# A change to a kernel

A Trainium2 kernel in Tile for eight cores. Each change is traced through the code before it is run; then its result is given, and at the end why.

## The inputs

From the reference program:

~~~python
D_MODEL = 2048
BATCH = 1
SEQ = 256
DEPTH = 2
D_CONV = D_MODEL // 2
CONV_WIDTH = 31
D_POOL = D_MODEL // 2
POOL_WINDOWS = (2, 4, 8, 16)
POOL_GROUP = D_POOL // len(POOL_WINDOWS)
D_SHORT = D_MODEL
SHORT_WIDTH = 3
D_FF = -(-8 * D_MODEL // (3 * 256)) * 256
N_EVEN = (DEPTH + 1) // 2
N_ODD = DEPTH // 2
EPS = 1e-6
kernel_name = 'hybrid_conformer_pool_shortconv_block'
_drawn_inputs = setup_float32
def setup_float32(seed: int = 0) -> dict:
    key = jax.random.key(0)
    ks = jax.random.split(key, 20)
    d = D_MODEL
    x = jax.random.normal(ks[0], (BATCH, SEQ, d), jnp.float32)
    mix_norm_e = 1.0 + 0.02 * jax.random.normal(ks[1], (N_EVEN, d), jnp.float32)
    w_in_e = _normal(ks[2], (N_EVEN, d, 2 * D_CONV + D_POOL), d)
    conv_w_e = _normal(ks[3], (N_EVEN, CONV_WIDTH, D_CONV), CONV_WIDTH)
    conv_b_e = 0.02 * jax.random.normal(ks[4], (N_EVEN, D_CONV), jnp.float32)
    ln_g_e = 1.0 + 0.02 * jax.random.normal(ks[5], (N_EVEN, D_CONV), jnp.float32)
    ln_b_e = 0.02 * jax.random.normal(ks[6], (N_EVEN, D_CONV), jnp.float32)
    w_pool_e = _normal(ks[7], (N_EVEN, len(POOL_WINDOWS), POOL_GROUP, POOL_GROUP), POOL_GROUP)
    pool_scale_e = 1.0 + 0.02 * jax.random.normal(ks[8], (N_EVEN, D_POOL), jnp.float32)
    w_out_e = _normal(ks[9], (N_EVEN, D_CONV + D_POOL, d), D_CONV + D_POOL)
    mix_norm_o = 1.0 + 0.02 * jax.random.normal(ks[10], (N_ODD, d), jnp.float32)
    w_in_o = _normal(ks[11], (N_ODD, d, 3 * D_SHORT), d)
    conv_w_o = _normal(ks[12], (N_ODD, SHORT_WIDTH, D_SHORT), SHORT_WIDTH)
    w_out_o = _normal(ks[13], (N_ODD, D_SHORT, d), D_SHORT)
    ffn_norm = 1.0 + 0.02 * jax.random.normal(ks[14], (DEPTH, d), jnp.float32)
    w_gate = _normal(ks[15], (DEPTH, d, D_FF), d)
    w_up = _normal(ks[16], (DEPTH, d, D_FF), d)
    w_down = _normal(ks[17], (DEPTH, D_FF, d), D_FF)
    final_norm = 1.0 + 0.02 * jax.random.normal(ks[18], (d,), jnp.float32)
    return {'x': x, 'mix_norm_e': mix_norm_e, 'w_in_e': w_in_e, 'conv_w_e': conv_w_e,
            'conv_b_e': conv_b_e, 'ln_g_e': ln_g_e, 'ln_b_e': ln_b_e, 'w_pool_e': w_pool_e,
            'pool_scale_e': pool_scale_e, 'w_out_e': w_out_e, 'mix_norm_o': mix_norm_o,
            'w_in_o': w_in_o, 'conv_w_o': conv_w_o, 'w_out_o': w_out_o, 'ffn_norm': ffn_norm,
            'w_gate': w_gate, 'w_up': w_up, 'w_down': w_down, 'final_norm': final_norm}
def setup_float32(seed=0):
    import zlib
    import numpy as np
    out = dict(_drawn_inputs(seed))
    spreads = {}
    factors = {'mix_norm_e': 2.921,
     'ln_g_e': 19.951,
     'ln_b_e': 21.259,
     'pool_scale_e': 4.055,
     'mix_norm_o': 2.696,
     'ffn_norm': 2.831,
     'final_norm': 8.082,
     'conv_b_e': 4.981}
    for name, (base, spread) in spreads.items():
        noise = np.random.default_rng([zlib.crc32(name.encode()), seed]).standard_normal(out[name].shape)
        drawn = base * np.exp(spread * noise) if base else spread * noise
        out[name] = __import__('jax').numpy.asarray(drawn.astype(out[name].dtype))
    for name, factor in factors.items():
        out[name] = (out[name] * factor).astype(out[name].dtype)
    return out
def setup_inputs():
    return {k: jnp.asarray(v).astype(jnp.bfloat16) for k, v in setup_float32(0).items()}
~~~

## The kernel

This version passes the check below. Parts that the changes do not touch are left out, as marked.

~~~python
import numpy as np
import concourse.bass as bass
from concourse import mybir
from concourse.libnrt import PhysicalAddress, get_dma_mask_from_physical, logical_to_physical_core_id
BF = mybir.dt.bfloat16
F32 = mybir.dt.float32
ALU = mybir.AluOpType
ACT = mybir.ActivationFunctionType
S8 = ("core_a", "core_b", "hbm")
P8 = ("core_b", "hbm", "core_a")
T = 128
EPS = 1e-6
def input_shard_spec():
    return {
        "x": (None, None, "core_a"),
        "mix_norm_e": (None, "core_a"),
        "w_in_e": (None, "core_a", None),
        "conv_w_e": (None, None, P8),
        "conv_b_e": (None, P8),
        "ln_g_e": (None, P8),
        "ln_b_e": (None, P8),
        "w_pool_e": (None, ("core_b", "hbm"), None, "core_a"),
# ... lines 23 to 33 left out
def _bands():
    t = np.arange(256)
    out = np.zeros((8, 128, 2, 256), np.float32)
    for r in range(8):
        w = (2, 4, 8, 16)[r % 4]
        cnt = np.minimum(t + 1, w).astype(np.float32)
        src, dst = t[:, None], t[None, :]
        b = ((src <= dst) & (src > dst - w)) / cnt[None, :] - (src == dst)
        out[r] = b.reshape(2, 128, 256).transpose(1, 0, 2)
    return out
def kernel(tc, ins, outs):
# ... lines 45 to 53 left out
    def rsqrt(pool, y, x, shape):
        t = pool.tile(shape, F32, name=f"rsq{shape[1]}")
        nc.vector.tensor_scalar(y.bitcast(I32), x.bitcast(I32), -0.5, float(0x5F376908), op0=ALU.mult, op1=ALU.add)
        for c in (1.5008789, 1.5000006):
            nc.vector.scalar_tensor_tensor(t[:], y, -0.5, y, op0=ALU.mult, op1=ALU.mult)
            nc.vector.tensor_tensor(t[:], t[:], x, op=ALU.mult)
            nc.vector.scalar_tensor_tensor(y, t[:], c, y, op0=ALU.add, op1=ALU.mult)
    loads = []
    window = [1 << 20]
    def wload(o, i, after=None):
        ins_ = nc.sync.dma_start(out=o, in_=i)
        if after is not None:
            tc.add_manual_dep(
                ins_.ins,
                after.ins.name,
                mybir.DependencyInfo(mybir.DependencyClass.Sync, mybir.DependencyReason.DATA),
                reason="hold weight loads behind an exchange",
            )
        size = 2 * int(np.prod(o.shape))
        ahead = size
        for prev, psize in reversed(loads):
            ahead += psize
            if ahead > window[0] + psize:
                tc.add_manual_dep(
                    ins_.ins,
                    prev.ins.name,
                    mybir.DependencyInfo(mybir.DependencyClass.Sync, mybir.DependencyReason.DATA),
                    reason="pace weight loads",
                )
                break
        loads.append((ins_, size))
        return ins_
    with (
        tc.sbuf_pool(name="keep", bufs=1) as keep,
        tc.sbuf_pool(name="tmp", bufs=2) as tmp,
        tc.psum_pool(name="psA", bufs=4) as psA,
        tc.psum_pool(name="psB", bufs=2) as psB,
        tc.psum_pool(name="psC", bufs=2) as psC,
    ):
        ident = keep.tile([128, 128], BF, name="ident")
        identf = keep.tile([128, 128], F32, name="identf")
        ones = keep.tile([128, 128], BF, name="ones")
        onesf = keep.tile([128, 128], F32, name="onesf")
        colw = keep.tile([128, 2], BF, name="colw")
        mhalf = keep.tile([128, 1], F32, name="mhalf")
        epst = keep.tile([128, 1], F32, name="epst")
        spinw = keep.tile([128, 128], BF, name="spinw")
        warm = keep.tile([128, 1], F32, name="warm")
        vec1 = keep.tile([128, 8], F32, name="vec1")
        vrow1 = keep.tile([8, 128], BF, name="vrow1")
        junk2 = keep.tile([128, 2], F32, name="junk2")
        veca = keep.tile([128, 31], F32, name="veca")
        vrowa = keep.tile([31, 128], BF, name="vrowa")
        NV = 16
        vrow = keep.tile([NV, 128], BF, name="vrow")
        vec = keep.tile([128, NV], F32, name="vec")
        gfin = keep.tile([128, 256], BF, name="gfin")
        h = [keep.tile([128, 2, T], F32, name=f"h{s}") for s in range(2)]
        hg = [keep.tile([128, 2, T], F32, name=f"hg{s}") for s in range(2)]
        htok = [hg[s][:].rearrange("p j t -> p (j t)") for s in range(2)]
        statr = [keep.tile([128, 8, 3], F32, name=f"statr{s}") for s in range(2)]
        pr = [keep.tile([128, 8, T], BF, name=f"pr{s}") for s in range(2)]
        ar = [keep.tile([128, 8, T], BF, name=f"ar{s}") for s in range(2)]
        hr = [[keep.tile([128, 8, 2 * T], BF, name=f"hr0_{s}") for s in range(2)],
              [keep.tile([128, 8, 2 * T + 2], BF, name=f"hr1_{s}") for s in range(2)]]
        hr.append(hr[0])
        sr = [[keep.tile([128, T], BF, name=f"sr{l}_{s}") for s in range(2)] for l in range(3)]
        fsr = [keep.tile([128, 8, 2], F32, name=f"fsr{s}") for s in range(2)]
        g0r = [keep.tile([128, 8, 3 * T], BF, name=f"g0r{s}") for s in range(2)]
        g1r = [keep.tile([128, 8, 2 * T], BF, name=f"g1r{s}") for s in range(2)]
        ghr = [keep.tile([128, 4, T], BF, name=f"ghr{s}") for s in range(2)]
        yr = [[pr[s], ar[s]] for s in range(2)]
        fr = hr[1]
        ssr = [keep.tile([128, 8, 1], F32, name=f"ssr{s}") for s in range(2)]
        swr = [keep.tile([128, 2 * T], BF, name="swr0"), keep.tile([128, 2 * T + 512], BF, name="swr1")]
        shared = [*ssr, *swr, *statr, *pr, *ar, *hr[0], *hr[1], *sr[0], *sr[1], *sr[2], *g0r, *g1r, *ghr, *fsr]
        gu0 = keep.tile([128, 16, 2, 384], BF, name="gu0")
        gu1 = keep.tile([128, 16, 2, 320], BF, name="gu1")
        wd = keep.tile([128, 8, 5, 256], BF, name="wd")
        wdh = keep.tile([128, 4, 256], BF, name="wdh")
        wo_e = keep.tile([128, 16, 256], BF, name="wo_e")
        sem_at = [0]
        NSEM = 34
        with tc.collective(
            replica_groups=[list(range(8))], shared_outs=[t[:] for t in shared], sems=NSEM
        ) as cc, tc.manual_schedule(engines={mybir.EngineType.PE, mybir.EngineType.Pool, mybir.EngineType.DVE, mybir.EngineType.Activation, mybir.EngineType.SP}):
            held = {}
            def swap(dst, src):
                sem = cc.sems[sem_at[0]]
                sem_at[0] += 1
                counts = set()
                for arm in tc.SwitchCoreId([mybir.EngineType.Pool], n=512):
                    to = PhysicalAddress.from_phys(
                        logical_to_physical_core_id(arm.logical ^ 4, arm.node_id_4, trn_type="TRN2"), node_id=arm.node_id_4
                    )
                    mask = get_dma_mask_from_physical(arm.pa.phys, to.phys)
                    cc.remote_dma(dst, src, remote_sem=sem, pid=to.pnc, routing_id=to.rid, dma_engine_mask=mask)
                    counts.add(bin(mask).count("1"))
                (n,) = counts
                cc.wait_inc(sem, n, acquire=[dst])
            def bcast(dst, src, pattern, hold=None, flush=True, **kw):
                key = hold if hold is not None else "one"
                if key not in held:
                    held[key] = [cc.sems[sem_at[0]], 0, []]
                    sem_at[0] += 1
                g = held[key]
                g[1] += cc.remote_dma_broadcast_einops(dst, src, remote_sem=g[0], repeat=pattern, **kw)
                g[2].append(dst)
                if flush:
                    cc.wait_inc(g[0], g[1], acquire=g[2])
                    del held[key]
            with tc.sbuf_pool(name="early", bufs=1) as early:
                xt = [early.tile([128, 1024], BF, name=f"xt{s}") for s in range(2)]
                xT = [early.tile([128, 8, T], BF, name=f"xT{s}") for s in range(2)]
                diag = early.tile([128, 31, 128], BF, name="diag")
                wgv = early.tile([128, 8, 2, 256], BF, name="wgv")
                wb = early.tile([128, 8, 256], BF, name="wb")
                wp = early.tile([128, 2, 128], BF, name="wp")
                band = early.tile([128, 2, 256], BF, name="band")
                aext = early.tile([128, 30 + 256], BF, name="aext")
                bt = [early.tile([128, 256], BF, name=f"bt{s}") for s in range(2)]
                x2 = ins["x"][0]
                win = ins["w_in_e"][0]
                def winsec(base):
                    return win[:, bass.ds((pid % 4) * 256 + base, 256)].rearrange("(k p) c -> p k c", p=128)
                sc, gp = nc.scalar, nc.gpsimd
                sc.dma_start(out=xt[0][:], in_=x2[0:128, :])
                sc.dma_start(out=ident[:], in_=ident_d[:])
                sc.dma_start(out=vrow1[:], in_=ins["mix_norm_e"][0].rearrange("(a b) -> a b", b=128))
                sc.dma_start(out=vrowa[:], in_=ins["conv_w_e"][0])
                nc.vector.memset(spinw[:], 0.0)
                nc.vector.memset(mhalf[:], -0.5)
                nc.vector.memset(epst[:], EPS)
                nc.vector.memset(warm[:], 0.0)
                half = v_pid // 4
                nc.vector.memset(junk2[:, bass.ds(half, 1)], 0.0)
                nc.vector.memset(junk2[:, bass.ds(1 - half, 1)], 0.0)
                sc.activation(warm[:], warm[:], ACT.Sigmoid)
                for k0 in (0, 4):
                    for i, base in enumerate((1024, 0)):
                        wload(wgv[:, k0:k0 + 4, i, :], winsec(base)[:, k0:k0 + 4, :])
                wload(xt[1][:], x2[128:256, :])
                window[0] = 704 << 10
                for k0 in (0, 4):
                    wload(wb[:, k0:k0 + 4, :], winsec(2048)[:, k0:k0 + 4, :])
                sy = nc.sync
                sy.dma_start(out=vrow[0:1, :], in_=ins["conv_b_e"][:])
                sy.dma_start(out=vrow[1:2, :], in_=ins["ln_g_e"][:])
                sy.dma_start(out=vrow[2:3, :], in_=ins["ln_b_e"][:])
                sy.dma_start(out=vrow[3:4, :], in_=ins["pool_scale_e"][:])
                sy.dma_start(out=vrow[4:8, :], in_=ins["ffn_norm"].rearrange("l (a b) -> (l a) b", b=128))
                sy.dma_start(out=vrow[8:10, :], in_=ins["mix_norm_o"][0].rearrange("(a b) -> a b", b=128))
                sy.dma_start(out=vrow[10:16, :], in_=ins["conv_w_o"][0].rearrange("k (a b) -> (k a) b", b=128))
                wload(band[:], bands[bass.ds(pid, 1)].rearrange("o p s t -> (o p) s t"))
                wload(wp[:], ins["w_pool_e"][0, 0].rearrange("(p i) c -> p i c", i=2))
                window[0] = 704 << 10
                woe = ins["w_out_e"][0].rearrange("(k p) c -> p k c", p=128)
                for k0 in (8, 12, 0, 4):
                    wload(wo_e[:, k0:k0 + 4, :], woe[:, k0:k0 + 4, :])
                KS = [*range(0, 16, 2), *range(1, 16, 2)]
                CHUNKS = ((0, 4), (4, 8), (8, 12), (12, 14), (14, 16))
                def kslice(k0, k1):
                    return slice(KS[k0], KS[k1 - 1] + 1, 2)
                def pieces(chunks):
                    return [(k, min(k + 2, k1)) for k0, k1 in chunks for k in range(k0, k1, 2)]
                def load_g0(l, chunks=CHUNKS, after=None):
                    g_ = ins["w_gate"][l].rearrange("(k p) c -> p k c", p=128)
                    u_ = ins["w_up"][l].rearrange("(k p) c -> p k c", p=128)
                    for k0, k1 in pieces(chunks):
                        ks = kslice(k0, k1)
                        wload(gu0[:, ks, 0, :], g_[:, ks, 0:384], after)
                        wload(gu0[:, ks, 1, :], u_[:, ks, 0:384], after)
                def load_g1(l, chunks, after=None):
                    g_ = ins["w_gate"][l].rearrange("(k p) c -> p k c", p=128)
                    u_ = ins["w_up"][l].rearrange("(k p) c -> p k c", p=128)
                    for k0, k1 in pieces(chunks):
                        ks = kslice(k0, k1)
                        wload(gu1[:, ks, 0, :], g_[:, ks, 384:704], after)
                        wload(gu1[:, ks, 1, :], u_[:, ks, 384:704], after)
                def load_d(l, after=None):
                    d_ = ins["w_down"][l]
                    dh = d_.rearrange("(r q) c -> r q c", q=704)[:, 640:704, :]
                    for a in range(4):
                        wload(wdh[:, a, :], dh[:, 16 * a:16 * a + 16, :], after)
                    for r in range(8):
                        if l == 1 and r == 5:
                            window[0] = 3 << 19
                        for t0, t1 in ((0, 3), (3, 5)):
                            wload(wd[:, r, t0:t1, :], d_[704 * r + 128 * t0:704 * r + 128 * t1, :].rearrange("(t p) c -> p t c", p=128), after)
                window[0] = 1 << 20
                load_g0(0, CHUNKS[:1])
                window[0] = 704 << 10
                load_g0(0, CHUNKS[1:])
                load_g1(0, CHUNKS)
                window[0] = 1 << 20
                load_d(0)
                window[0] = 704 << 10
                nc.gpsimd.memset(onesf[:], 1.0)
                nc.gpsimd.memset(ones[:], 1.0)
                nc.gpsimd.memset(aext[:, 0:30], 0.0)
                nc.gpsimd.memset(colw[:, 0:1], 1.0 / 1024)
                nc.gpsimd.memset(colw[:, 1:2], -1.0 / 1024)
                wps = psC.tile([128, 128], F32, name="wps", tag="C")
                def spin(n):
                    for _ in range(n):
                        nc.tensor.matmul(wps[:], spinw[:], spinw[:], start=True, stop=True)
                nc.tensor.matmul(wps[:, 0:64], spinw[:], spinw[:, bass.ds((pe_pid % 4) * 16, 64)], start=True, stop=True)
                spin(20)
                ssqs = [early.tile([128, 1], F32, name=f"ssq{s}") for s in range(2)]
                rcol = [None, None]
                rrow = [None, None]
                def xsq(s):
                    junk = tmp.tile([128, 1024], BF, name="junk")
                    nc.scalar.activation(junk[:], xt[s][:], ACT.Square, accum_out=ssqs[s][:])
                    bcast(ssr[s][:], ssqs[s][:], "R p f -> S p R f")
                def xtrans(s, px, k0, k1):
                    for k in range(k0, k1):
                        nc.tensor.transpose(px[:, k - k0, :], xt[s][:, 128 * k:128 * k + 128], ident[:])
                def xevac_v(s, px, at, k0, k1):
                    g_ = vec1[:, k0:k1].unsqueeze(2).to_broadcast([128, k1 - k0, T])
                    nc.vector.tensor_tensor(xT[s][:, k0:k1, :], px[:, k0 - at:k1 - at, :], g_, op=ALU.mult)
                def xevac_s(s, px, at, k0, k1):
                    for k in range(k0, k1):
                        nc.scalar.mul(xT[s][:, k, :], px[:, k - at, :], vec1[:, k:k + 1])
                def xpose(s):
                    pa_ = psA.tile([128, 6, T], BF, name="pxa", tag="A")
                    pb_ = psA.tile([128, 2, T], BF, name="pxb", tag="A")
                    xtrans(s, pa_, 0, 6)
                    xtrans(s, pb_, 6, 8)
                    xevac_v(s, pa_, 0, 0, 2)
                    xevac_v(s, pa_, 0, 2, 6)
                    xevac_s(s, pb_, 6, 6, 8)
                def rfac(s):
                    t_ = tmp.tile([128, 1], F32, name="rst")
                    nc.vector.reduce_sum(t_[:], ssr[s][:], axis=mybir.AxisListType.XY)
                    nc.vector.tensor_scalar(t_[:], t_[:], 1.0 / 8192, EPS, op0=ALU.mult, op1=ALU.add)
                    rcol[s] = early.tile([128, 1], F32, name=f"rcol{s}")
                    nc.gpsimd.tensor_tensor(rcol[s][:], t_[:], mhalf[:], op=ALU.pow)
                def rfac2(s):
                    dr = tmp.tile([128, 128], F32, name="dr")
                    nc.vector.tensor_scalar(dr[:], identf[:], rcol[s][:, 0:1], None, op0=ALU.mult)
                    pr_ = psC.tile([128, T], F32, name="prr", tag="C")
                    nc.tensor.matmul(pr_[:], onesf[:], dr[:], start=True, stop=True)
                    rrow[s] = early.tile([128, T], F32, name=f"rrow{s}")
                    nc.vector.tensor_copy(rrow[s][:], pr_[:])
                def diags(ks, eng):
                    for k in ks:
                        if eng is nc.scalar:
                            eng.mul(diag[:, k, :], ident[:], veca[:, k:k + 1])
                        else:
                            eng.tensor_scalar(diag[:, k, :], ident[:], veca[:, k:k + 1], None, op0=ALU.mult)
                def xown():
                    pxo = psC.tile([128, 2, 2, T], BF, name="pxo", tag="C")
                    for s in range(2):
                        for j in range(2):
                            nc.tensor.transpose(pxo[:, s, j, :], xt[s][:, bass.ds((pe_pid % 4) * 256 + 128 * j, 128)], ident[:])
                    for s in range(2):
                        nc.scalar.copy(h[s][:], pxo[:, s])
                def xgain():
                    for s in range(2):
                        for j in range(2):
                            nc.vector.tensor_scalar(hg[s][:, j, :], h[s][:, j, :], gv[:, j:j + 1], None, op0=ALU.mult)
                swp = [early.tile([128, 2 * T], BF, name="swp0"), early.tile([128, 2 * T + 512], BF, name="swp1")]
                def gateval(s, pgv):
                    for q in range(2):
                        for i in range(2):
                            for k in range(4 * q, 4 * q + 4):
                                for c in range(2):
                                    nc.tensor.matmul(pgv[:, c, i, :], wgv[:, k, i, 128 * c:128 * c + 128], xT[s][:, k, :], start=k == 0 and i == 0 and c == 0, stop=k == 7 and i == 1 and c == 1)
                def gv_send(s, pgv):
                    nc.vector.tensor_copy(swp[s][:, 0:2 * T], pgv[:, bass.ds(1 - half, 1)].rearrange("p o i t -> p (o i t)"))
                def gv_own(s, pgv):
                    o_ = tmp.tile([128, 2, T], F32, name="gvo")
                    nc.vector.tensor_copy(o_[:].rearrange("p i t -> p (i t)"), pgv[:, bass.ds(half, 1)].rearrange("p o i t -> p (o i t)"))
                    return o_
                def glu(s, o_):
                    sg = tmp.tile([128, T], F32, name="sg")
                    for i in range(2):
                        nc.vector.tensor_tensor(o_[:, i, :], o_[:, i, :], swr[s][:, T * i:T * i + T], op=ALU.add)
                        nc.vector.tensor_tensor(o_[:, i, :], o_[:, i, :], rrow[s][:], op=ALU.mult)
                        if i == 0:
                            nc.scalar.activation(sg[:], o_[:, 0, :], ACT.Sigmoid)
                    nc.vector.tensor_tensor(aext[:, 30 + T * s:30 + T * s + T], o_[:, 1, :], sg[:], op=ALU.mult)
                ac = [early.tile([128, T], F32, name=f"ac{s}") for s in range(2)]
                st = [[early.tile([128, T], BF, name=f"st{s}_{i}") for i in range(2)] for s in range(2)]
                lnv = [{} for s in range(2)]
                def conv(s, pc=None, k0=0, k1=31):
                    if pc is None:
                        pc = psC.tile([128, T], F32, name="pc", tag="C")
                    for k in range(k0, k1):
                        nc.tensor.matmul(pc[:], diag[:, k, :], aext[:, T * s + k:T * s + k + T], start=k == 0, stop=k == 30)
                    if k1 < 31:
                        return pc
                    nc.vector.tensor_scalar(st[s][0][:], pc[:], vec[:, 0:1], None, op0=ALU.add)
                    nc.scalar.activation(st[s][1][:], pc[:], ACT.Square, bias=vec[:, 0:1])
                    return pc
                def stats(s, pc):
                    pst = psC.tile([128, 3], F32, name="pst", tag="C")
                    nc.tensor.matmul(pst[:, 0:2], st[s][0][:], colw[:, 0:2], start=True, stop=True)
                    nc.tensor.matmul(pst[:, 2:3], st[s][1][:], colw[:, 0:1], start=True, stop=True)
                    scol = tmp.tile([128, 3], F32, name="scol")
                    nc.vector.tensor_copy(scol[:], pst[:])
                    bcast(statr[s][:], scol[:], "R p f -> S p R f")
                    nc.vector.tensor_scalar(ac[s][:], pc[:], vec[:, 0:1], None, op0=ALU.add)
                def b_proj(s):
                    pb = psB.tile([128, 256], F32, name="pb", tag="B")
                    for k in range(8):
                        nc.tensor.matmul(pb[:], xT[s][:, k, :], wb[:, k, :], start=k == 0, stop=k == 7)
                    nc.scalar.mul(swp[1][:, 2 * T + 256 * s:2 * T + 256 * s + 256], pb[:], rcol[s][:, 0:1])
                def b_sum(s):
                    b_ = slice(2 * T + 256 * s, 2 * T + 256 * s + 256)
                    nc.vector.tensor_tensor(bt[s][:], swp[1][:, b_], swr[1][:, b_], op=ALU.add)
                def pool_a(s):
                    pp = psB.tile([128, 2, T], F32, name="pp", tag="B")
                    for i in range(2):
                        for s2 in range(s + 1):
                            nc.tensor.matmul(pp[:, i, :], bt[s2][:, i::2], band[:, s2, T * s:T * s + T], start=s2 == 0, stop=s2 == s)
                    pl = tmp.tile([128, 2, T], BF, name="pl")
                    nc.scalar.copy(pl[:], pp[:])
                    return pl
                def pool_b(s, pl):
                    pq = psB.tile([128, T], F32, name="pq", tag="B")
                    for i in range(2):
                        nc.tensor.matmul(pq[:], wp[:, i, :], pl[:, i, :], start=i == 0, stop=i == 1)
                    po = tmp.tile([128, T], BF, name="po")
                    nc.scalar.mul(po[:], pq[:], vec[:, 3:4])
                    bcast(pr[s][:], po[:], "R p f -> S p R f")
                def ln_m(s):
                    m3 = tmp.tile([128, 3], F32, name="m3")
                    nc.vector.reduce_sum(m3[:], statr[s][:].rearrange("p r f -> p f r"), axis=mybir.AxisListType.X)
                    va = tmp.tile([128, 1], F32, name="va")
                    nc.vector.scalar_tensor_tensor(va[:], m3[:, 0:1], m3[:, 1:2], m3[:, 2:3], op0=ALU.mult, op1=ALU.add)
                    nc.vector.tensor_scalar(va[:], va[:], 0.0, EPS, op0=ALU.max, op1=ALU.add)
                    sd = tmp.tile([128, 1], F32, name="sd")
                    nc.gpsimd.tensor_tensor(sd[:], va[:], mhalf[:], op=ALU.pow)
                    return m3, sd
                def ln_d(m3, sd):
                    dl = tmp.tile([128, 2, 128], F32, name="dl")
                    nc.vector.tensor_scalar(dl[:, 0, :], identf[:], sd[:, 0:1], None, op0=ALU.mult)
                    nc.vector.tensor_scalar(dl[:, 1, :], identf[:], sd[:, 0:1], m3[:, 1:2], op0=ALU.mult, op1=ALU.mult)
                    return dl
                def ln_a(s, dl):
                    ps = psC.tile([128, 2 * T], F32, name="pls", tag="C")
                    xc = tmp.tile([128, T], F32, name="xc")
                    for i, op in enumerate((ALU.mult, ALU.add)):
                        nc.tensor.matmul(ps[:, T * i:T * i + T], onesf[:], dl[:, i, :], start=True, stop=True)
                    for i, op in enumerate((ALU.mult, ALU.add)):
                        nc.vector.tensor_tensor(xc[:], (ac[s] if i == 0 else xc)[:], ps[:, T * i:T * i + T], op=op)
                    return xc
                def ln_b(s, xc):
                    sg = tmp.tile([128, T], F32, name="sg2")
                    nc.scalar.activation(sg[:], xc[:], ACT.Sigmoid, scale=vec[:, 1:2], bias=vec[:, 2:3])
                    y = tmp.tile([128, T], F32, name="y")
                    nc.vector.tensor_scalar(y[:], xc[:], vec[:, 1:2], vec[:, 2:3], op0=ALU.mult, op1=ALU.add)
                    ao = tmp.tile([128, T], BF, name="ao")
                    nc.vector.tensor_tensor(ao[:], y[:], sg[:], op=ALU.mult)
                    bcast(ar[s][:], ao[:], "R p f -> S p R f")
                vps1 = psC.tile([128, 8], BF, name="vps1", tag="C")
                nc.tensor.transpose(vps1[:], vrow1[:], ident[0:8, 0:8])
                nc.vector.tensor_copy(vec1[:], vps1[:])
                xsq(0)
                xpose(0)
                vpsa = psC.tile([128, 31], BF, name="vpsa", tag="C")
                nc.tensor.transpose(vpsa[:], vrowa[:], ident[0:31, 0:31])
                nc.vector.tensor_copy(veca[:], vpsa[:])
                nc.gpsimd.tensor_copy(identf[:], ident[:])
                for t_ in (*sr[0], *sr[1], *sr[2]):
                    nc.gpsimd.memset(t_[:], 0.0)
                rfac(0)
                diags(range(0, 5), nc.vector)
                diags((7, 8, 10, 11), nc.scalar)
                diags((6, 9), nc.gpsimd)
                pgv0 = psB.tile([128, 2, 2, T], F32, name="pgv", tag="B")
                gateval(0, pgv0)
                rfac2(0)
                gv_send(0, pgv0)
                swap(swr[0][:], swp[0][:])
                own0 = gv_own(0, pgv0)
                xsq(1)
                xpose(1)
                diags((12, 15, 18, 21), nc.gpsimd)
                pgv1 = psB.tile([128, 2, 2, T], F32, name="pgv", tag="B")
                gateval(1, pgv1)
                glu(0, own0)
                diags((13, 16, 19, 22, 25, 28), nc.scalar)
                diags((5, 14, 17, 20, 23, 24, 26, 27, 29, 30), nc.vector)
                rfac(1)
                vps = psC.tile([128, NV], BF, name="vps", tag="C")
                nc.tensor.transpose(vps[:], vrow[:], ident[0:NV, 0:NV])
                nc.vector.tensor_copy(vec[:], vps[:])
                xown()
                pc0 = conv(0)
                stats(0, pc0)
                b_proj(0)
                gv_send(1, pgv1)
                b_proj(1)
                swap(swr[1][:], swp[1][:])
                sq2048 = float(np.sqrt(2048.0))
                gv = keep.tile([128, 6], F32, name="gv")
                nc.vector.tensor_scalar(gv[:], vec[:, 4:10], sq2048, None, op0=ALU.mult)
                own1 = gv_own(1, pgv1)
                rfac2(1)
                lnm0 = ln_m(0)
                lnd0 = ln_d(*lnm0)
                b_sum(0)
                pl0 = pool_a(0)
                xc0 = ln_a(0, lnd0)
                pool_b(0, pl0)
                ln_b(0, xc0)
                glu(1, own1)
                b_sum(1)
                xgain()
                GC = (0, 4, 2)
                sent = [None]
                def resid(s, po, l, split=False, mid=None):
                    hb = tmp.tile([128, 2, T], BF, name="hb")
                    for j in range(2):
                        p_ = po[j][:] if split else po[:, j, :]
                        sent[0] = nc.vector.scalar_tensor_tensor(hb[:, j, :], p_, gv[:, GC[l] + j:GC[l] + j + 1], hg[s][:, j, :], op0=ALU.mult, op1=ALU.add)
                        if split:
                            bcast(hr[l][s][:, :, T * j:T * j + T], hb[:, j, :], "R p f -> S p R f", hold=None if s == 0 else "hb", flush=s == 0 or j == 1)
                    if mid is not None:
                        mid()
                    if split:
                        for j in range(2):
                            nc.vector.tensor_tensor(h[s][:, j, :], h[s][:, j, :], po[j][:], op=ALU.add)
                    else:
                        bcast(hr[l][s][:, :, 0:2 * T], hb[:].rearrange("p j t -> p (j t)"), "R p f -> S p R f")
                        nc.vector.tensor_tensor(h[s][:], h[s][:], po[:], op=ALU.add)
                    hq = tmp.tile([128, 2, T], BF, name="hq", tag="hq")
                    nc.scalar.activation(hq[:], h[s][:], ACT.Square)
                    def send():
                        pss = psC.tile([128, T], F32, name="pss", tag="C")
                        for j in range(2):
                            nc.tensor.matmul(pss[:], ones[:], hq[:, j, :], start=j == 0, stop=j == 1)
                        srow = tmp.tile([1, 2 * T], BF, name="srow2")
                        nc.vector.tensor_copy(srow[:, 0:T], pss[0:1, :])
                        nc.vector.tensor_tensor(srow[:, T:2 * T], pss[0:1, :], srow[:, 0:T], op=ALU.subtract)
                        bcast(sr[l][s][0:16, :], srow[:], "R p (i f) -> S (i R p) f", sizes={"i": 2})
                        if l < 2:
                            for j in range(2):
                                nc.vector.tensor_scalar(hg[s][:, j, :], h[s][:, j, :], gv[:, GC[l + 1] + j:GC[l + 1] + j + 1], None, op0=ALU.mult)
                    return send
                def rnorm(l, s):
                    pr_ = psC.tile([128, T], F32, name="prn", tag="C")
                    nc.tensor.matmul(pr_[:], ones[:], sr[l][s][:], start=True, stop=True)
                    R = tmp.tile([128, T], F32, name="R")
                    vs = tmp.tile([128, T], F32, name="vs")
                    nc.vector.tensor_scalar(vs[:], pr_[:], 2048 * EPS, None, op0=ALU.add)
                    rsqrt(tmp, R[:], vs[:], [128, T])
                    return R
                def hk(l, s, k):
                    return hr[l][s][:, k // 2, T * (k % 2):T * (k % 2) + T]
                def bc3(R, n):
                    return R[:].unsqueeze(1).to_broadcast([128, n, T])
                def gu_group0(l, s, mid):
                    pg = psA.tile([128, 3, T], F32, name="pg0", tag="A")
                    pu = psA.tile([128, 3, T], F32, name="pu0", tag="A")
                    for q, (k0, k1) in enumerate(CHUNKS):
                        for i, ps in enumerate((pg, pu)):
                            for m in range(3):
                                for k in KS[k0:k1]:
                                    nc.tensor.matmul(ps[:, m, :], gu0[:, k, i, 128 * m:128 * m + 128], hk(l, s, k), start=k == 0 and m == 0, stop=k == 15 and m == 2)
                        for f in mid.get(q, ()):
                            f()
                    R = Rs[s]
                    gr = tmp.tile([128, 3, T], BF, name="gr")
                    nc.vector.tensor_tensor(gr[:], pg[:], bc3(R, 3), op=ALU.mult)
                    nc.scalar.activation(gr[:], gr[:], ACT.Silu)
                    ur = tmp.tile([128, 3, T], BF, name="ur")
# ... lines 524 to 526 left out
                def gu_group1(l, s, R, mid={}):
                    pg = psA.tile([128, 3, T], F32, name="pg1", tag="A")
                    pu = psA.tile([128, 2, T], F32, name="pu1", tag="A")
                    for q, (k0, k1) in enumerate(CHUNKS):
                        for i, ps in enumerate((pg, pu)):
                            for m in range(2):
                                for k in KS[k0:k1]:
                                    nc.tensor.matmul(ps[:, m, :], gu1[:, k, i, 128 * m:128 * m + 128], hk(l, s, k), start=k == 0 and m == 0, stop=i == 1 and k == 15 and m == 1)
                        for f in mid.get(q, ()):
                            f()
                    for k in range(16):
                        for i in range(2):
                            nc.tensor.matmul(pg[64 * i:64 * i + 64, 2, :], gu1[:, k, i, 256:320], hk(l, s, k), start=False, stop=k == 15)
                    ur = tmp.tile([128, 2, T], BF, name="ur1")
                    nc.vector.tensor_tensor(ur[:], pu[:], bc3(R, 2), op=ALU.mult)
                    gr = tmp.tile([128, 3, T], BF, name="gr1")
                    gh = tmp.tile([64, T], BF, name="gh")
                    uh = tmp.tile([64, T], BF, name="uh")
# ... lines 545 to 553 left out
                def ktiles(s):
                    g0 = [[(wd[:, r, t, :], g0r[s][:, r, T * t:T * t + T]) for t in range(3)] for r in range(8)]
                    g1 = [[(wd[:, r, 3 + t, :], g1r[s][:, r, T * t:T * t + T]) for t in range(2)] for r in range(8)]
                    if s == 0:
                        ks = [x for r in range(8) for x in g0[r] + g1[r]]
                    else:
                        ks = sum(g0, []) + sum(g1, [])
                    gh = [(wdh[:, a, :], ghr[s][:, a, :]) for a in range(4)]
                    return gh + ks if s == 0 else ks + gh
                Rs = [None, None]
                def mkR(l, s):
                    def f():
                        Rs[s] = rnorm(l, s)
                    return f
                def ffn_up(l, mid):
                    gu_group0(l, 0, mid)
                    gu_group0(l, 1, {1: [mkR(l, 1)]})
                    gu_group1(l, 0, Rs[0])
                    gu_group1(l, 1, Rs[1])
                pos = [[psA.tile([128, T], F32, name="poe0", tag="A") for _ in range(2)], None]
                po1 = None
                def wout_e(s, part, mid=None):
                    nonlocal po1
                    if pos[s] is None:
                        po1 = psB.tile([128, 2, T], F32, name="poe1", tag="B")
                        pos[s] = [po1[:, 0, :], po1[:, 1, :]]
                    for j in range(2):
                        if j == 1 and mid is not None:
                            mid()
                        for k in range(8):
                            if part == 0:
# ... lines 585 to 594 left out
                def mid1():
                    stats(1, pc1)
                mid1()
                pl1 = [pool_a(1)]
                snd0()
                ln1.append(ln_m(1))
                ln1.append(ln_d(*ln1[0]))
                def first():
                    pool_b(1, pl1[0])
                    ln_b(1, ln1[2])
                    nc.scalar.activation(warm[:], warm[:], ACT.Silu)
                snd1 = []
                def last():
                    wout_e(1, 1)
                    snd1.append(resid(1, po1, 0))
                gu_group0(0, 0, {1: [lambda: ln1.append(ln_a(1, ln1[1])), first, mkR(0, 0)], 3: [lambda: wout_e(1, 0)], 4: [last]})
            with tc.sbuf_pool(name="late", bufs=1, reuse_waits="tile") as late:
                wi = late.tile([128, 16, 3, 256], BF, name="wi")
                wo_o = late.tile([128, 16, 256], BF, name="wo_o")
                win_o = ins["w_in_o"][0]
                for sec in (1, 2, 0):
                    v_ = win_o[:, bass.ds(pid * 256 + 2048 * sec, 256)].rearrange("(k p) c -> p k c", p=128)
                    for q in range(4):
                        ks = slice(4 * q, 4 * q + 4)
                        wload(wi[:, ks, sec, :], v_[:, ks, :])
                woo = ins["w_out_o"][0].rearrange("(k p) c -> p k c", p=128)
                for q in range(4):
                    wload(wo_o[:, 4 * q:4 * q + 4, :], woo[:, 4 * q:4 * q + 4, :])
                gu_group1(0, 0, Rs[0], {1: [lambda: snd1[0]()]})
                gu_group0(0, 1, {2: [mkR(0, 1)]})
                gu_group1(0, 1, Rs[1])
                load_g0(1)
                snd = None
                for s in range(2):
                    po = psB.tile([128, 2, T], F32, name="pod", tag="B")
                    ks = ktiles(s)
                    for j in range(2):
                        for i, (w_, a_) in enumerate(ks):
                            nc.tensor.matmul(po[:, j, :], w_[:, 128 * j:128 * j + 128], a_, start=i == 0, stop=i == len(ks) - 1)
                        if j == 0 and snd is not None:
                            snd()
                    snd = resid(s, po, 1)
                cv = late.tile([128, 2, 2 + 256], F32, name="cv")
                nc.vector.memset(cv[:, :, 0:2], 0.0)
                def sec(s, n, js, ps, at=0):
                    for j in js:
                        for k in range(16):
                            nc.tensor.matmul(ps[:, j - at, :], wi[:, k, n, 128 * j:128 * j + 128], hk(1, s, k), start=k == 0, stop=k == 15)
                def conv_a(s, pv_, cr):
                    o0 = 2 + T * s
                    cys = []
                    for j in range(2):
                        nc.vector.tensor_tensor(cv[:, j, o0:o0 + T], pv_[j][:, 0, :], cr[:, j, :], op=ALU.mult)
                        cy = tmp.tile([128, T], F32, name="cy")
                        nc.scalar.mul(cy[:], cv[:, j, o0 - 2:o0 - 2 + T], vec[:, 10 + j:11 + j])
                        cys.append(cy)
                    return cys
                def conv_b(s, cys, R):
                    o0 = 2 + T * s
                    for tap in (1, 2):
                        for j, cy in enumerate(cys):
                            w_ = vec[:, 10 + 2 * tap + j:11 + 2 * tap + j]
                            nc.vector.scalar_tensor_tensor(cy[:], cv[:, j, o0 - 2 + tap:o0 - 2 + tap + T], w_, cy[:], op0=ALU.mult, op1=ALU.add)
                    for cy in cys:
                        nc.vector.tensor_tensor(cy[:], cy[:], R[:], op=ALU.mult)
                def wout_o(s, mid=None):
                    po = [psB.tile([128, T], F32, name="poo", tag="B") for _ in range(2)]
                    for j in range(2):
                        for k in range(16):
                            nc.tensor.matmul(po[j][:], wo_o[:, k, 128 * j:128 * j + 128], yr[s][k % 2][:, k // 2, :], start=k == 0, stop=k == 15)
                    return resid(s, po, 2, split=True, mid=mid)
                snd_o = [None, None]
                for s in range(2):
                    pcc = psA.tile([128, 2, T], F32, name="pcc", tag="A")
                    pv_ = [psA.tile([128, 1, T], F32, name="pvv", tag="A") for _ in range(2)]
                    sec(s, 1, (0,), pcc)
                    R = rnorm(1, s)
                    sec(s, 1, (1,), pcc)
                    R2 = tmp.tile([128, T], F32, name="R2")
                    nc.vector.tensor_tensor(R2[:], R[:], R[:], op=ALU.mult)
                    cr = tmp.tile([128, 2, T], F32, name="cr", tag="cr")
# ... lines 676 to 681 left out
                    if s == 1:
                        snd_o[0] = wout_o(0, lambda: conv_b(s, cy, R))
                    else:
                        conv_b(s, cy, R)
                    pb_ = [psA.tile([128, 1, T], F32, name="pbb0", tag="A"), psA.tile([128, 1, T], F32, name="pbb1", tag="A")]
                    yb = tmp.tile([128, 2, T], BF, name="yb")
# ... lines 688 to 691 left out
                def totok(s):
                    pt = psC.tile([128, 256], F32, name="pt", tag="C")
                    for j in range(2):
                        nc.tensor.transpose(pt[:, 128 * j:128 * j + 128], h[s][:, j, :], identf[:])
                    nc.scalar.copy(htok[s], pt[:])
# ... lines 697 to 701 left out
                def wout_1():
                    snd_o[1] = wout_o(1)
                ffn_up(2, {0: [snd_o[0]], 1: [wout_1], 2: [mkR(2, 0)], 3: [lambda: (snd_o[1](), totok(1))]})
                nc.scalar.activation(warm[:], warm[:], ACT.Sqrt)
                def finish(s, engs):
                    tot = tmp.tile([128, 1], F32, name="tot")
                    nc.vector.reduce_sum(tot[:], fsr[s][:], axis=mybir.AxisListType.XY)
                    nc.scalar.activation(tot[:], tot[:], ACT.Sqrt, scale=1.0 / 2048, bias=epst[:, 0:1])
                    tr = tmp.tile([128, 1], F32, name="tr")
# ... lines 711 to 718 left out
                for s in range(2):
                    ks = ktiles(s)
                    fs = tmp.tile([128, 2], F32, name="fs")
                    css = (slice(0, 128), slice(128, 256)) if s == 0 else (slice(0, 176), slice(176, 256))
                    pfs = [psB.tile([128, cs.stop - cs.start], F32, name="pf", tag="B") for cs in css]
                    parts = ((0, 34), (34, 44)) if s == 0 else ((0, 44),)
                    for k0, k1 in parts:
                        for c, cs in enumerate(css):
                            for i in range(k0, k1):
                                w_, a_ = ks[i]
                                nc.tensor.matmul(pfs[c][:], a_, w_[:, cs], start=i == 0, stop=i == len(ks) - 1)
# ... lines 730 to 735 left out
                            fin = tmp.tile([128, w], F32, name="fin", tag="cr")
                            nc.vector.tensor_tensor(fin[:], pf[:], htok[s][:, cs], op=ALU.add)
                            fq = tmp.tile([128, w], BF, name="fq", tag="hq")
                            nc.scalar.activation(fq[:], fin[:], ACT.Square, accum_out=fs[:, c:c + 1])
                            pay = tmp.tile([128, w], BF, name="pay")
# ... lines 741 to 746 left out
~~~

## The check

Each version is built for the chip and then run in the instruction-level simulator with its race detector on. The run must end, and the outputs must be finite and agree with the reference within bounds. A version can fail by a data race, a semaphore race, a deadlock, NaN or inf, wrong values, a read of memory that it has not written, or a refusal by the build. The simulator fills memory that was never written with NaN and refuses most reads of bytes that still belong to an earlier tile. Tile gives a tile its slot at its first write; tiles of one tag take their slots in the order in which the code first writes them, while other ready work may be reordered; a deadlock over slots is found when the kernel is built.

## Change 1, to the kernel above

~~~diff
--- before.py
+++ after.py
@@ -194,8 +194,6 @@
                         wload(wgv[:, k0:k0 + 4, i, :], winsec(base)[:, k0:k0 + 4, :])
                 wload(xt[1][:], x2[128:256, :])
                 window[0] = 704 << 10
-                for k0 in (0, 4):
-                    wload(wb[:, k0:k0 + 4, :], winsec(2048)[:, k0:k0 + 4, :])
                 sy = nc.sync
                 sy.dma_start(out=vrow[0:1, :], in_=ins["conv_b_e"][:])
                 sy.dma_start(out=vrow[1:2, :], in_=ins["ln_g_e"][:])
@@ -204,6 +202,8 @@
                 sy.dma_start(out=vrow[4:8, :], in_=ins["ffn_norm"].rearrange("l (a b) -> (l a) b", b=128))
                 sy.dma_start(out=vrow[8:10, :], in_=ins["mix_norm_o"][0].rearrange("(a b) -> a b", b=128))
                 sy.dma_start(out=vrow[10:16, :], in_=ins["conv_w_o"][0].rearrange("k (a b) -> (k a) b", b=128))
+                for k0 in (0, 4):
+                    wload(wb[:, k0:k0 + 4, :], winsec(2048)[:, k0:k0 + 4, :])
                 wload(band[:], bands[bass.ds(pid, 1)].rearrange("o p s t -> (o p) s t"))
                 wload(wp[:], ins["w_pool_e"][0, 0].rearrange("(p i) c -> p i c", i=2))
                 window[0] = 704 << 10
@@ -258,7 +258,7 @@
                     for _ in range(n):
                         nc.tensor.matmul(wps[:], spinw[:], spinw[:], start=True, stop=True)
                 nc.tensor.matmul(wps[:, 0:64], spinw[:], spinw[:, bass.ds((pe_pid % 4) * 16, 64)], start=True, stop=True)
-                spin(20)
+                spin(10)
                 ssqs = [early.tile([128, 1], F32, name=f"ssq{s}") for s in range(2)]
                 rcol = [None, None]
                 rrow = [None, None]
@@ -275,11 +275,13 @@
                 def xevac_s(s, px, at, k0, k1):
                     for k in range(k0, k1):
                         nc.scalar.mul(xT[s][:, k, :], px[:, k - at, :], vec1[:, k:k + 1])
-                def xpose(s):
+                def xpose(s, mid=None):
                     pa_ = psA.tile([128, 6, T], BF, name="pxa", tag="A")
                     pb_ = psA.tile([128, 2, T], BF, name="pxb", tag="A")
                     xtrans(s, pa_, 0, 6)
                     xtrans(s, pb_, 6, 8)
+                    if mid is not None:
+                        mid()
                     xevac_v(s, pa_, 0, 0, 2)
                     xevac_v(s, pa_, 0, 2, 6)
                     xevac_s(s, pb_, 6, 6, 8)
@@ -400,11 +402,13 @@
                     for i, op in enumerate((ALU.mult, ALU.add)):
                         nc.vector.tensor_tensor(xc[:], (ac[s] if i == 0 else xc)[:], ps[:, T * i:T * i + T], op=op)
                     return xc
-                def ln_b(s, xc):
+                def ln_b(s, xc, mid=None):
                     sg = tmp.tile([128, T], F32, name="sg2")
                     nc.scalar.activation(sg[:], xc[:], ACT.Sigmoid, scale=vec[:, 1:2], bias=vec[:, 2:3])
                     y = tmp.tile([128, T], F32, name="y")
                     nc.vector.tensor_scalar(y[:], xc[:], vec[:, 1:2], vec[:, 2:3], op0=ALU.mult, op1=ALU.add)
+                    if mid is not None:
+                        mid()
                     ao = tmp.tile([128, T], BF, name="ao")
                     nc.vector.tensor_tensor(ao[:], y[:], sg[:], op=ALU.mult)
                     bcast(ar[s][:], ao[:], "R p f -> S p R f")
@@ -425,12 +429,11 @@
                 diags((6, 9), nc.gpsimd)
                 pgv0 = psB.tile([128, 2, 2, T], F32, name="pgv", tag="B")
                 gateval(0, pgv0)
-                rfac2(0)
                 gv_send(0, pgv0)
                 swap(swr[0][:], swp[0][:])
+                xsq(1)
+                xpose(1, lambda: rfac2(0))
                 own0 = gv_own(0, pgv0)
-                xsq(1)
-                xpose(1)
                 diags((12, 15, 18, 21), nc.gpsimd)
                 pgv1 = psB.tile([128, 2, 2, T], F32, name="pgv", tag="B")
                 gateval(1, pgv1)
@@ -441,25 +444,27 @@
                 vps = psC.tile([128, NV], BF, name="vps", tag="C")
                 nc.tensor.transpose(vps[:], vrow[:], ident[0:NV, 0:NV])
                 nc.vector.tensor_copy(vec[:], vps[:])
-                xown()
+                gv_send(1, pgv1)
                 pc0 = conv(0)
+                b_proj(0)
                 stats(0, pc0)
-                b_proj(0)
-                gv_send(1, pgv1)
                 b_proj(1)
                 swap(swr[1][:], swp[1][:])
+                xown()
+                lnm0 = ln_m(0)
                 sq2048 = float(np.sqrt(2048.0))
                 gv = keep.tile([128, 6], F32, name="gv")
                 nc.vector.tensor_scalar(gv[:], vec[:, 4:10], sq2048, None, op0=ALU.mult)
                 own1 = gv_own(1, pgv1)
                 rfac2(1)
-                lnm0 = ln_m(0)
                 lnd0 = ln_d(*lnm0)
-                b_sum(0)
+                xc0 = ln_a(0, lnd0)
+                spin(6)
+                ln_b(0, xc0, lambda: b_sum(0))
                 pl0 = pool_a(0)
-                xc0 = ln_a(0, lnd0)
+                spin(6)
                 pool_b(0, pl0)
-                ln_b(0, xc0)
+                spin(6)
                 glu(1, own1)
                 b_sum(1)
                 xgain()
~~~

### Trace

**Step 1. The hunks, in order.**
- Hunks 1 and 2: the two `wload(wb...)` DMAs move behind the seven `vrow` DMAs on the SP queue. `wb`, `loads`.
- Hunk 3: `spin(20)` becomes `spin(10)`. PSUM tile `wps`, pool psC, tag "C".
- Hunk 4: `xpose` gets a `mid` hook between its transposes and evacuations. Tag "A".
- Hunk 5: `ln_b` gets a `mid` hook between `y` and `ao`.
- Hunk 6: `rfac2(0)` moves into `xpose(1)`; `own0` moves behind it. Tags "B" and "C", `rrow[0]`.
- Hunk 7: `gv_send(1)` goes before `conv(0)`; `b_proj(0)` before `stats(0)`; `xown` behind the second swap; `ln_m(0)` before `gv_own(1)`; `ln_a` and `ln_b` before `pool_a` and `pool_b`; `b_sum(0)` inside `ln_b`; three new `spin(6)` calls on `wps`.

**Step 2. The `wb` loads.** Does anything read `wb` before it is written? The only reader is `b_proj`: `nc.tensor.matmul(pb[:], xT[s][:, k, :], wb[:, k, :], ...)`, traced far later. The pieces are k 0..3 and 4..7, so all 8 k are written. The order of entries in `loads` is unchanged, because the `vrow` DMAs are not `wload` calls and `window[0]` stays at `704 << 10` across both places. The pacing edges therefore come out as before.

**Step 3. `xpose(1, lambda: rfac2(0))`.** removed The lambda runs inside the call, so `rrow[0]` exists when `glu(0, own0)` reads it afterwards. On PE the order is eight transposes into `pxa` and `pxb`, then the `prr` matmul, then `gateval(1)`. On DVE it is `dr`, the `rrow` copy, then the `xevac_v` calls. The `prr` matmul needs `dr`, and `dr` does not need the evacuations. No cycle here.

Tag "A" holds four slots and two calls use two each, so both fit at once.

**Step 4. `own0` and tag "B".** `pgv0` is one 2 KiB bank and is read by `gv_send(0)` and `gv_own(0)`. `pgv1` takes the second slot. `b_proj(0)` then needs a slot: `pgv0` is released by `gv_own(0)`, which reads nothing but `pgv0`. `b_proj(1)` needs the first `pb` to be read by `nc.scalar.mul(swp[1]..., rcol[0])`. On ACT this stands after conv's Square, which needs `pc`, traced before. Closed: `own0 = gv_own(0, pgv0)` stands before `b_proj(0)`, and the `nc.scalar.mul` that reads the first `pb` before `b_proj(1)`.

**Step 5. Semaphores.** One `swap` or one-shot `bcast` takes one index of `cc.sems`. The calls are reordered (the `ar[0]` broadcast now comes before the `pr[0]` one), but their number is the same, and every core runs the same trace. Each of these indices still pairs one send with one `wait_inc`. `b_sum(0)` inside `ln_b` reads `swr[1]`, which is acquired by the `wait_inc` of `swap(swr[1][:], swp[1][:])`, traced earlier. `swp[1]` columns 0..255 are written by `gv_send(1)` and 256..767 by the two `b_proj` calls, all traced before that swap. No unwritten byte is sent.

**Step 6. `xown` and `ln_m`.** `h` is written by `xown`, and its first printed reader, `xgain`, still follows it. `ln_m(0)` reads `statr[0]` after the broadcast in `stats(0)`. `vec` is written before `conv(0)`. These are in order.

**Step 7. The new `spin(6)` calls: how long does `wps` live?** The lines are `wps = psC.tile([128, 128], F32, name="wps", tag="C")` and `nc.tensor.matmul(wps[:], spinw[:], spinw[:], start=True, stop=True)`. Its pool is `tc.psum_pool(name="psC", bufs=2)`, so tag "C" has two slots. Before the change its last accessor was the 20th spin matmul, ahead of every other tag "C" tile. Now the last accessor is the third `spin(6)`, behind `pool_b(0, pl0)`. A tile's release depends on all its accessors, so `wps` keeps its slot from its first matmul until that point. Every tag "C" tile written in between shares one slot.

**Step 8. Run the tag "C" tiles through the one remaining slot.** Slot 0 is `wps`.
- `vps1` takes slot 1 and is copied into `vec1`; free.
- `vpsa` takes it and is copied into `veca`; free.
- `prr` of `rfac2(0)` takes it and is copied into `rrow[0]`; free.
- `vps` takes it and is copied into `vec`; free.
- `pc` of `conv(0)` takes it. Readers: the DVE op into `st[0][0]`, the ACT Square into `st[0][1]`, and in `stats` the line `nc.vector.tensor_scalar(ac[s][:], pc[:], vec[:, 0:1], None, op0=ALU.add)`.
- `pst` of `stats(0)` needs a slot at its first write, `nc.tensor.matmul(pst[:, 0:2], ...)`. Slot 0 is `wps`, slot 1 is `pc`.

Which event frees one?
- Slot 1 is freed after the `ac` op. In code order on DVE that op stands behind `nc.vector.tensor_copy(scol[:], pst[:])`, which waits for the `pst` matmuls.
- Slot 0 is freed after the last spin matmul. On PE that stands behind the `pst` matmuls.

Both ways lead back to the `pst` matmul. That is a cycle.

**Step 9. Could reordering break it?** If DVE were free to issue `ac` before `scol`, `pc` would be released and `pst` could take slot 1. The kernel opens `tc.manual_schedule(engines={... PE, ... Pool, ... DVE, ... Activation, ... SP})`, which names both PE and DVE, and the interleaving by `mid` hooks makes sense only if these engines keep the written order. On that reading `ac` stays behind `scol`. How this construct orders an engine is the one uncertain link. The same pair in the earlier version needed two slots and had them, since `wps` was dead by then.

**Step 10. Could the slot pass to a later tile while `wps` is still in use?** That would require a release before the last accessor, which the release rule of step 7 excludes. If slots were handed out in strict rotation instead, `vpsa` would be the one to wait for `wps`, and the cycle would only come earlier.

**Step 11. The rest.** `spinw` is zeroed by a DVE memset, so the spins make no NaN. Tag "B" after the swap: `pp` then `pq`, with `pgv1` read by `gv_own(1)` before them; no further cycle. The left-out lines (parts of `wout_e`, `gu_group0`, `gu_group1`, `finish`) come after this point and do not bear on it.

**Step 12. Weighing.** Data flow, semaphore counts and tags "A" and "B" close. The one fault is the prolonged life of `wps`: two slots, with `wps`, `pc` and `pst` all needing one at once. With engines in code order it is certain, and it would be met while the kernel is built, as a deadlock over the slots of tag "C". The forecast is a deadlock, with doubt left only for a schedule that moves `ac` ahead of `scol`.

Verdict before the run: it deadlocks (chance of passing: 12 in 100).

### Result

The version deadlocked.

~~~text
concourse.bass_interp.DeadlockException: Deadlock detected!
Tile pst_1033 (needed by I-1034, InstMatmult from kernel.py::354) is waiting for a slot of tag 'C' of pool 'psC' (bufs=2); all of that tag's slots are held by pc_989, wps_277.
If the tiles on a line above must be live at the same time, raise bufs= for their tag or give some of them another tag.
Core 0, ins I-1035, InstMatmult from kernel.py::355 deadlocked waiting for instruction I-1034, InstMatmult from kernel.py::354 to start in instruction I-1035
Core 0, ins I-1037, InstTensorCopy from kernel.py::357 deadlocked waiting for instruction I-1035, InstMatmult from kernel.py::355 to complete in instruction I-1037
Core 0, ins I-1037, InstTensorCopy from kernel.py::357 deadlocked waiting for instruction I-1034, InstMatmult from kernel.py::354 to complete in instruction I-1037
Core 0, ins I-1038, InstRemoteDMABroadcastHostgenTriggerAnt from kernel.py::160 deadlocked waiting for instruction I-1037, InstTensorCopy from kernel.py::357 to complete in instruction I-1038
Core 0, ins I-1039, InstRemoteWaitInc from kernel.py::163 deadlocked waiting for instruction I-1038, InstRemoteDMABroadcastHostgenTriggerAnt from kernel.py::160 to complete in instruction I-1039
Core 0, ins I-1040, InstTensorScalarPtr from kernel.py::359 deadlocked waiting for instruction I-1037, InstTensorCopy from kernel.py::357 to start in instruction I-1040
Core 0, ins I-1042, InstMatmult from kernel.py::363 deadlocked waiting for instruction I-1035, InstMatmult from kernel.py::355 to start in instruction I-1042
Core 0, ins I-1043, InstMatmult from kernel.py::363 deadlocked waiting for instruction I-1042, InstMatmult from kernel.py::363 to start in instruction I-1043
Core 0, ins I-1044, InstMatmult from kernel.py::363 deadlocked waiting for instruction I-1043, InstMatmult from kernel.py::363 to start in instruction I-1044
Core 0, ins I-1045, InstMatmult from kernels/tile_own_7f6
~~~

## Trying a fix

Step 8 found it: `pst_1033`, needed by I-1034 at line 354, waits for tag 'C' (`bufs=2`), held by `pc_989` and `wps_277`. The cut message closes with I-1037 and I-1040. The late `spin(6)` calls prolong `wps`; each spin needs its own short-lived tile, since PSUM's eight banks are allotted.

~~~diff
--- before.py
+++ after.py
@@ -256,6 +256,7 @@
                 wps = psC.tile([128, 128], F32, name="wps", tag="C")
                 def spin(n):
+                    ws = psC.tile([128, 128], F32, name="ws", tag="C")
                     for _ in range(n):
-                        nc.tensor.matmul(wps[:], spinw[:], spinw[:], start=True, stop=True)
+                        nc.tensor.matmul(ws[:], spinw[:], spinw[:], start=True, stop=True)
                 nc.tensor.matmul(wps[:, 0:64], spinw[:], spinw[:, bass.ds((pe_pid % 4) * 16, 64)], start=True, stop=True)
                 spin(10)
~~~

`wps` now ends with its single early matmul, so `pc` and `pst` get both slots of tag "C". `pxo`, `prr`, `pls` and the three late `ws` tiles follow in turn, each freed by an evacuation or by TensorE itself. No bank is added. Tag "B" and the Pool sends also appear to close. The remaining risk is a hidden fault in the reordered exchanges or in left-out lines. Chance of passing: 84 in 100.

The patched version passed the check.

The run confirms that ending `wps` early frees tag "C" for `pc` and `pst`, and that nothing behind it fails; it was not run on a chip. The patch cures the fault for the check and keeps all three late `spin(6)` calls. "The cut message closes with I-1037 and I-1040" holds for the cycle on the side of `pc`, not for the end of the message: the last line shown is I-1045's. "Each spin needs its own" overstates: only the late ones need a tile apart from `wps`.

## Why change 1 failed

A slot stays held until its tile's last access, and a new tile of the tag waits at its first write when all slots are taken. The rule comes from the message and from the release over all accessors that step 7 uses. In the earlier kernel `spin(20)` was the last use of `wps`, so both slots of tag "C" were free for `pc` and `pst`.

On a chip. The build stops while the instructions are being ordered, so no program exists and nothing reaches a chip.

The trace in hindsight. The forecast of the trace was right, and steps 7 and 8 decided it. Step 9 left open whether DVE keeps the written order; I-1040 waiting for I-1037 to start settles that it does here. The message gives only the holders, so the numbering of slots in step 8 is the trace's own. Step 11 is false where it places all the left-out lines after this point: lines 23 to 33 and 45 to 53 stand before it. The strict rotation of step 10 was not tried. The patched version lends support to the finding of steps 3 to 6 that the rest of the reordering closes.

To carry over. When a change adds a later use of an existing tile of a pool, extend that tile's life to the new last access and recount the tag's slots for every tile first written in between, following the written order of each engine that `tc.manual_schedule` names.
